# A change to a kernel

A Trainium2 kernel in raw Bass. Each change is traced through the code before it is run; then its result is given, and at the end why.

## The inputs

From the reference program:

~~~python
D_MODEL = 1024
BATCH = 1
SEQ = 1024
DEPTH = 1
HEAD_DIM = 64
Q_BLOCK = 128
CONV_WIDTH = 3
CONV_CH = 256
DSA_HEADS = 4
IDX_HEADS = 4
IDX_DIM = 64
DSA_TOPK_MAX = 256
FOX_HEADS = 4
SWA_HEADS = 4
SWA_KV_HEADS = 2
WINDOW = 128
N_BRANCH = 4
BRANCH_WIDTH = 256
D_FF = -(-8 * D_MODEL // (3 * 256)) * 256
RMS_EPS = 1e-6
N_MOD = 6
IN_SIZES = (
    CONV_CH, CONV_CH, CONV_CH,
    DSA_HEADS * HEAD_DIM, HEAD_DIM, HEAD_DIM,
    IDX_HEADS * IDX_DIM, IDX_DIM, IDX_HEADS,
    FOX_HEADS * HEAD_DIM, FOX_HEADS * HEAD_DIM, FOX_HEADS * HEAD_DIM, FOX_HEADS,
    SWA_HEADS * HEAD_DIM, SWA_KV_HEADS * HEAD_DIM, SWA_KV_HEADS * HEAD_DIM,
    N_BRANCH * D_MODEL,
)
IN_WIDTH = sum(IN_SIZES)
kernel_name = "hybrid_gated_parallel_mixers"
_drawn_inputs = setup_inputs
def setup_inputs(seed: int = 0) -> dict:
    key = jax.random.key(seed)
    ks = jax.random.split(key, 16)
    nrm = lambda k, shape, s: jax.random.normal(k, shape, jnp.float32) * s
    return {
        "x": nrm(ks[0], (BATCH, SEQ, D_MODEL), 1.0),
        "c": nrm(ks[1], (BATCH, D_MODEL), 1.0),
        "w_ada": nrm(ks[2], (DEPTH, D_MODEL, N_MOD * D_MODEL), 0.5 * D_MODEL ** -0.5),
        "b_ada": nrm(ks[3], (DEPTH, N_MOD * D_MODEL), 0.02),
        "norm_g": 1.0 + nrm(ks[4], (DEPTH, 4, D_MODEL), 0.05),
        "w_in": nrm(ks[5], (DEPTH, D_MODEL, IN_WIDTH), D_MODEL ** -0.5),
        "conv_w": nrm(ks[6], (DEPTH, CONV_WIDTH, CONV_CH), CONV_WIDTH ** -0.5),
        "fox_bias": 2.0 + nrm(ks[7], (DEPTH, FOX_HEADS), 0.5),
        "swa_sinks": nrm(ks[8], (DEPTH, SWA_HEADS), 0.5),
        "w_branch": nrm(ks[9], (DEPTH, N_BRANCH, BRANCH_WIDTH, D_MODEL), BRANCH_WIDTH ** -0.5),
        "w_o": nrm(ks[10], (DEPTH, D_MODEL, D_MODEL), D_MODEL ** -0.5),
        "w_gate": nrm(ks[11], (DEPTH, D_MODEL, D_FF), D_MODEL ** -0.5),
        "w_up": nrm(ks[12], (DEPTH, D_MODEL, D_FF), D_MODEL ** -0.5),
        "w_down": nrm(ks[13], (DEPTH, D_FF, D_MODEL), D_FF ** -0.5),
    }
def setup_inputs(seed=0):
    import zlib
    import numpy as np
    out = dict(_drawn_inputs(seed))
    spreads = {}
    factors = {'fox_bias': 2.905, 'swa_sinks': 8.0}
    for name, (base, spread) in spreads.items():
        noise = np.random.default_rng([zlib.crc32(name.encode()), seed]).standard_normal(out[name].shape)
        drawn = base * np.exp(spread * noise) if base else spread * noise
        out[name] = __import__('jax').numpy.asarray(drawn.astype(out[name].dtype))
    for name, factor in factors.items():
        out[name] = (out[name] * factor).astype(out[name].dtype)
    return out
~~~

## The kernel

This version passes the check below. Parts that the changes do not touch are left out, as marked.

~~~python
from contextlib import ExitStack, contextmanager
import concourse.bass as bass
from concourse import mybir
F32 = mybir.dt.float32
F32R = mybir.dt.float32r
BF16 = mybir.dt.bfloat16
ALU = mybir.AluOpType
ACT = mybir.ActivationFunctionType
P = 128
D = 1024
L = 1024
KT = D // P
TT = L // P
HALF = 512
HD = 64
HEADS = 4
BW = 256
BT = BW // P
FF = -(-8 * D // (3 * 256)) * 256
FT = FF // P
FG = FT // 2
TOPK = min(256, L // 4)
KB0 = TOPK // P
WINDOW = 128
EPS = 1e-6
SCORE_ROUNDS, SWA_ROUNDS = 4, (5, 7)
BIG = 1e30
TAKEN = -3e38
VD, VF, VS, VWI, VFF = 0, 64, 320, 448, 452
VN = 456
T_IDX, T_CONV, T_FOX, T_SWA, T_AFS = 0, 3, 9, 13, 16
T_DSA = T_AFS + 3 * KT
T_GD = T_DSA + 3
T_WO = T_GD + KT
T_WO2 = T_WO + KT
T_FFN = T_WO2 + KT
GT = (KT + BT) * P
FFN_AT = (0, 1, 3, 5)
FFN_AHEAD = ((1,), (2, 3), (4, 5), (6,))
U_FOX, U_SWA, U_DSA = 0, HEADS * TT, HEADS * TT + TT
O_FOX, O_SWA, O_DSA = 0, 2 * TT, 3 * TT
MIX0 = 1
class Order:
    def __init__(self, eng, sem):
        self.eng, self.sem, self.base, self.k = eng, sem, 0, 0
    def mark(self, ins):
        ins.then_inc(self.sem, 1)
        self.k += 1
    def wait(self):
        self.eng.wait_ge(self.sem, self.base + self.k)
    def then_wait(self, ins):
        self.mark(ins)
        self.wait()
    @contextmanager
    def loop(self, n, per):
        start = self.base + self.k
        with self.eng.Fori(0, n) as i:
            self.base, self.k = start + i * per, 0
            yield i
            assert self.k == per, (self.k, per)
        self.base, self.k = start + n * per, 0
def build(nc, x, w_z, w_v, w_gates, w_o, w_ffn, w_ada, cols, rows, per_head, consts, window_bias, distance, out):
    with ExitStack() as ctx:
        def sb(name, shape, dt=F32):
            return ctx.enter_context(nc.sbuf_tensor(name, shape, dt))
        def sem(name):
            return ctx.enter_context(nc.semaphore(name))
# ... lines 68 to 73 left out
        region_a = sb("region_a", [P, 8 * L])
# ... lines 75 to 98 left out
        ps = ctx.enter_context(nc.psum_tensor("ps", [P, 8, HALF], F32))
        ya_dram = nc.dram_tensor("ya_dram", (P, BT, L), F32, kind="Internal").ap()
        mix_dram = nc.dram_tensor("mix_dram", (P, KT, L), F32, kind="Internal").ap()
# ... lines 102 to 118 left out
        y_tok = [region_b[:, at:at + BW], diag[:, :, :].rearrange("p a n -> p (a n)")]
        raw_v = region_b[:, TT * VN:TT * VN + KT * VN]
        ada_raw = [region_b[:, i * D:(i + 1) * D] for i in range(3)]
        ada_sum2 = region_b[:, TT * VN:TT * VN + 4 * D].rearrange("p (c n) -> p c n", c=4)
        x1 = region_b[:, :].rearrange("p (t n) -> p t n", t=8)
        ada_sum1 = region_c[:, :].rearrange("p (c n) -> p c n", c=2)
        forget = ada_sum1
        y_s = region_c[:, :].rearrange("p (c n) -> p c n", c=BT)
        g_row = [region_c[:, 0:L], region_c[:, L:2 * L]]
# ... lines 128 to 131 left out
        def y_hi(buf):
            return y_t[:, buf, 0]
        def y_lo(buf):
            return y_t[:, buf, 1]
        vw = y_t[:, :, :, :, :].rearrange("p a b c n -> p (a b c n)")
        vw_hi_flat, vw_lo_flat = vw[:, 0:KT * VN], vw[:, 4 * L:4 * L + KT * VN]
        vw_hi, vw_lo = (v.rearrange("p (k n) -> p k n", k=KT) for v in (vw_hi_flat, vw_lo_flat))
        vw_half = [slice(i * KT // 2 * VN, (i + 1) * KT // 2 * VN) for i in range(2)]
        ys = [vw[:, i * L:(i + 1) * L] for i in range(8)]
        stacks = {T_IDX: ("q", (ys[0], ys[1]), region_c[:, 0:L]), T_IDX + 1: ("q", (ys[2], ys[3]), region_c[:, L:2 * L]),
# ... lines 142 to 150 left out
        rows_of = [slice(0, HD), slice(HD, P)]
        def lo_halves(T):
            return 2 * sum(t < T for t in stack_order)
        s_pack = sem("s_pack")
        s_rows = sem("s_rows")
        s_xt = [sem(f"s_xt{t}") for t in range(TT)]
        s_x = sem("s_x")
        s_ada = [sem(f"s_ada{i}") for i in range(3)]
        s_ada_used = sem("s_ada_used")
        s_raw = [sem("s_raw0"), sem("s_raw1")]
        s_rawv = sem("s_rawv")
        s_w_hi = sem("s_w_hi")
        s_w_lo = sem("s_w_lo")
        s_vw_hi = sem("s_vw_hi")
        s_vw_lo = sem("s_vw_lo")
        s_silu = sem("s_silu")
        s_mod = sem("s_mod")
        s_root = sem("s_root")
        s_norm = sem("s_norm")
        s_ht = sem("s_ht")
        s_hval = sem("s_hval")
        s_hval_act = sem("s_hval_act")
# ... lines 173 to 214 left out
        s_ot = sem("s_ot")
# ... lines 216 to 222 left out
        s_yf = sem("s_yf")
# ... lines 224 to 234 left out
        def group_of(u):
            kind, b, h = units[u]
            if kind == "fox":
                return O_FOX + h // 2 * TT + b, h % 2 == 0, h % 2 == 1
            if kind == "swa":
                return O_SWA + b, True, True
            return O_DSA + b, h == 0, h == HEADS - 1
        def group_bank(u):
            return ps[:, 2 + group_of(u)[0] % 2, :]
        def group_turned(u, y):
            kind, b, h = units[u]
            src = group_bank(u)[:, BW:2 * BW].rearrange("p (c n) -> p c n", c=BT)
            q = slice(b * P, (b + 1) * P)
            if kind == "fox":
                return y[:, h // 2, q], src[:, 0]
            return y[:, :, q], src
        def window_cols(ap, b):
            v = ap.rearrange("p (h n) -> p h n", h=HEADS)
            return v[:, :, P:2 * P] if b == 0 else v
        def logits_ps(u):
            return ps[:, 4 + 2 * (u % 2):6 + 2 * (u % 2), :].rearrange("p a n -> p (a n)")
        def z_dest(T, half):
            c = slice(half * HALF, (half + 1) * HALF)
            if T < T_FOX:
                return z[:, (0, 1, 2, 3, 0, 2)[T - T_CONV], c], 1.0
            if T < T_AFS:
                return z[:, T - T_SWA, c], HD ** -0.5 if T < T_SWA + 2 else 1.0
            assert False, T
        def wo_place(T):
            dt, half = (T - T_WO) % KT, int(T >= T_WO2)
            return dt, half, 6 * half + dt % 2
        def stack_scale(T):
            return HD ** -0.5 if stacks[T][0] == "q" and T >= T_FOX else 1.0
        def stack_parts(T):
            kind, hi, _ = stacks[T]
            return [(slice(0, P), hi[0])] if kind == "k" else list(zip(rows_of, hi))
        def score_units(n):
            every = [(b, h) for b in range(KB0, TT) for h in range(HEADS)]
            return [(i, *every[i]) for i in range(3 * n, min(3 * n + 3, len(every)))]
        def gate_tiles(T):
            return T_AFS <= T < T_DSA or T_GD <= T < T_WO
        def width(T):
            return GT if gate_tiles(T) else D
# ... lines 278 to 281 left out
        def _(sp):
            sp.dma_start(col_pack[:, :], cols).then_inc(s_pack, 16)
            sp.dma_start(head_pack[:, :], per_head).then_inc(s_pack, 16)
            sp.dma_start(const[:, :, :], consts).then_inc(s_pack, 16)
            def ada_load(n, chunk, k):
                if n >= 3:
                    sp.wait_ge(s_ada_used, n - 2)
                sp.dma_start(ada_raw[n % 3], w_ada[chunk, k]).then_inc(s_ada[n % 3], 16)
            def tile_load(T, src, i=0, step=0):
                if T >= 2:
                    sp.wait_ge(s_w_lo, T - 1 + i * step)
                sp.dma_start(raw[:, T % 2, 0:src.shape[-1]], src).then_inc(s_raw[T % 2], 16)
            def x_load(t):
                sp.dma_start(xs[:, t], x[t * P:(t + 1) * P, :]).then_inc(s_xt[t], 16)
            x_load(0)
            x_load(1)
            for chunk in range(2):
                for k in range(KT):
                    ada_load(chunk * KT + k, chunk, k)
                sp.dma_start(raw_v[:, vw_half[chunk]], w_v[:, vw_half[chunk]]).then_inc(s_rawv, 16)
            for t in range(2, TT):
                x_load(t)
            for T in range(T_AFS):
                tile_load(T, w_z[T])
                if T == T_FOX:
                    for ch in range(BT):
# ... lines 308 to 311 left out
            for j in range(2):
                tile_load(T_AFS + j, w_gates[j])
            sp.wait_ge(s_of, O_SWA)
            sp.wait_ge(s_ya_out, 16 * BT)
            for ch in range(BT):
                sp.dma_start(ya_back[:, ch], ya_dram[:, ch, :]).then_inc(s_ya_in, 16)
            with sp.Fori(0, 3 * KT // 2 - 1) as i:
                for j in range(2):
                    tile_load(T_AFS + 2 + j, w_gates[i * 2 + (2 + j)], i, 2)
            tile_load(T_DSA, w_z[T_AFS])
            tile_load(T_DSA + 1, w_z[T_AFS + 1])
            for dt in range(KT):
                sp.wait_ge(s_mix, MIX0 + 2 * (2 * KT + dt + 1))
                sp.dma_start(mix_dram[:, dt, :], z[:, dt]).then_inc(s_spill, 16)
            sp.dma_start(region_d[:, :], distance).then_inc(s_table, 16)
            tile_load(T_DSA + 2, w_z[T_AFS + 2])
            for j in range(2):
                tile_load(T_GD + j, w_gates[3 * KT + j])
            sp.wait_ge(s_of, O_DSA + TT)
            sp.wait_ge(s_spill, 16 * KT)
            for dt in range(KT):
                sp.dma_start(z[:, dt], mix_dram[:, dt, :]).then_inc(s_refill, 16)
            for k in range(KT):
                for j in range(4):
                    ada_load(2 * KT + 4 * k + j, 2 + j, k)
                T = T_GD + 2 + k
                tile_load(T, w_gates[3 * KT + T - T_GD] if T < T_WO else w_o[T - T_WO])
            sp.wait_ge(s_ada_used, 6 * KT)
            for j in range(2):
                sp.dma_start(ada_raw[1 + j], rows[j:j + 1, :].partition_broadcast(P)).then_inc(s_rows, 16)
                sp.dma_start(g_row[j], rows[2 + j:3 + j, :].partition_broadcast(P)).then_inc(s_rows, 16)
            for dt in range(2, 4):
                tile_load(T_WO + dt, w_o[dt])
            sp.wait_ge(s_mod, 4)
            for t in range(TT):
                sp.dma_start(x1[:, t], x[t * P:(t + 1) * P, :]).then_inc(s_x, 16)
            for T in range(T_WO + 4, T_FFN):
                tile_load(T, w_o[(T - T_WO) % KT])
            with sp.Fori(0, FG) as i:
                for j in range(6):
                    tile_load(T_FFN + j, w_ffn[i * 6 + j], i, 6)
            for t in range(TT):
                sp.wait_ge(s_final, t + 1)
                sp.dma_start(out[t * P:(t + 1) * P, :], x1[:, t]).then_inc(s_out, 16)
            sp.wait_ge(s_out, 16 * TT)
        @block.tensor
        def _(pe):
            def product(o, a_hi, a_lo, m_hi, m_lo, first, last):
                pe.matmul(o, a_hi, m_hi, start=first, stop=False)
                pe.matmul(o, a_hi, m_lo, start=False, stop=False)
                return pe.matmul(o, a_lo, m_hi, start=False, stop=last)
            def tile_half(o, slot, half, k0=0, n=KT, m_hi=h_hi, m_lo=h_lo, ready=None):
                for k in range(n):
                    if ready is not None:
                        pe.wait_ge(ready, k + 1)
                    w = slice((k0 + k) * P, (k0 + k + 1) * P)
                    c = slice(half * HALF, (half + 1) * HALF)
                    mm = product(o, w_t[:, slot, 0, w], w_t[:, slot, 1, w], m_hi[:, k, c], m_lo[:, k, c],
                                 k == 0, k == n - 1)
                return mm
            def turn_x(t):
                pe.wait_ge(s_norm, t + 1)
                if t >= 2:
                    pe.wait_ge(s_hval, 2 * (t - 1))
                for k in range(KT):
                    mm = pe.transpose(ps[:, 2 * (t % 2) + k // 4, (k % 4) * P:(k % 4 + 1) * P],
                                      xs[:, t, k * P:(k + 1) * P], ident)
                mm.then_inc(s_ht, 1)
            def norm_x1(t):
                pe.wait_ge(s_norm, TT + t + 1)
                pe.wait_ge(s_hval, 2 * TT + max(t - 1, 0))
                if t >= 2:
                    pe.wait_ge(s_hval_act, t - 1)
                for k in range(KT):
                    mm = pe.matmul(ps[:, 2 * (t % 2) + k // 4, (k % 4) * P:(k % 4 + 1) * P],
                                   x1[:, t, k * P:(k + 1) * P], diag[:, t % 2, :], start=True, stop=True)
                mm.then_inc(s_ht, 1)
            pe.wait_ge(s_pack, 48)
            for t in range(2):
                turn_x(t)
            for c in range(2):
                pe.wait_ge(s_ada_used, (c + 1) * KT)
                for k in range(KT):
                    mm = pe.matmul(ps[:, 5, c * KT + k:c * KT + k + 1], ada_sum1[:, c, k * P:(k + 1) * P],
                                   ones[:, 0:1], start=True, stop=True)
            mm.then_inc(s_mod, 1)
            def token_major(t):
                pe.wait_ge(s_h, 2 * (t + 1))
                if t >= 2:
                    pe.wait_ge(s_vn, t - 1)
                c = slice(t * P, (t + 1) * P)
                for k in range(KT):
                    if t == 0 and k == KT // 2:
                        pe.wait_ge(s_vw_lo, 2)
                    mm = product(ps[:, 4 + t % 2, 0:VN], h_hi[:, k, c], h_lo[:, k, c], vw_hi[:, k, :],
                                 vw_lo[:, k, :], k == 0, k == KT - 1)
                mm.then_inc(s_v, 1)
            pe.wait_ge(s_vw_lo, 1)
            pe.wait_ge(s_mod, 2)
            for t in range(2, TT):
                turn_x(t)
                token_major(t - 2)
            token_major(TT - 2)
            token_major(TT - 1)
            def z_half(T, half):
                e = 2 * T + half
                if half == 0:
                    pe.wait_ge(s_w_lo, T + 1)
                if e >= 2:
                    pe.wait_ge(s_zf, e - 1)
                if T - 1 in stacks:
                    pe.wait_ge(s_z_lo, lo_halves(T - 1) + half + 1)
                tile_half(ps[:, half, :], T % 2, half).then_inc(s_z, 1)
            def z_group(T0, n):
                for T in range(T0, T0 + n):
                    z_half(T, 0)
                    z_half(T, 1)
            def wo_tile(T):
                _, half, bank = wo_place(T)
                pe.wait_ge(s_w_lo, T + 1)
                pe.wait_ge(s_zf, 2 * (T - (T > T_WO)))
                tile_half(ps[:, bank, :], T % 2, half, ready=s_mix_lo if T == T_WO else None).then_inc(s_z, 2)
            def stack_product(o, Tq, Tk, head, q, k):
                i = head % 2
                _, keys, keys_lo = stacks[Tk]
                queries, hi_rows = stacks[Tq][1][i], rows_of[i]
                pe.matmul(o, queries[:, q], keys[i % len(keys)][:, k], start=True, stop=False)
                return pe.matmul(o, queries[hi_rows, q], keys_lo[hi_rows, k], start=False, stop=True)
# ... lines 440 to 457 left out
            def forget_sums(h0):
                for j in range(2):
                    pe.wait_ge(s_fu, h0 + j + 1)
                    if h0 == 0:
                        pe.wait_ge(s_relu, r)
                    for c in range(2):
                        mm = pe.matmul(ps[:, 4 + 2 * j + c, :], minus, lg[j][:, c * HALF:(c + 1) * HALF],
                                       start=True, stop=True)
                    mm.then_inc(s_fp, 1)
# ... lines 467 to 492 left out
            def turn(u):
                kind, b, h = units[u]
                pe.wait_ge(s_exp, u + 1)
                if u >= 1:
                    pe.wait_ge(s_pt, u)
                blocks = [2 * hh + c for hh in range(HEADS) for c in ((0, 1) if b else (1,))] \
                    if kind == "swa" else range(b + 1)
                for c in blocks:
                    mm = pe.transpose(ps[:, c // 4, (c % 4) * P:(c % 4 + 1) * P],
                                      lg[u % 2][:, c * P:(c + 1) * P], ident)
                mm.then_inc(s_t, 1)
# ... lines 504 to 522 left out
            def turn_out(u):
                g, _, last = group_of(u)
                if not last:
                    return
                pe.wait_ge(s_y_tok, g + 1)
                for c in range(1 if units[u][0] == "fox" else BT):
                    mm = pe.transpose(group_bank(u)[:, BW + c * P:BW + (c + 1) * P],
                                      y_tok[g % 2][:, c * P:(c + 1) * P], ident)
                mm.then_inc(s_turned, 1)
# ... lines 532 to 565 left out
            def gate_pairs(T0, buf):
                with pe.Fori(0, KT // 2) as i:
                    for j in range(2):
                        pe.wait_ge(s_w_lo, i * 2 + (T0 + j + 1))
                        for half in range(2):
                            pe.wait_ge(s_zf, i * 4 + (2 * (T0 + j) + half - 1))
                            slot = (T0 + j) % 2
                            tile_half(ps[:, half, :], slot, half)
                            tile_half(ps[:, 2 + half, :], slot, half, KT, BT, y_hi(buf), y_lo(buf)) \
                                .then_inc(s_z, 1)
# ... lines 576 to 589 left out
            for j, chunk in ((0, 0), (1, 3)):
                for c in range(2):
                    mm = pe.matmul(ps[:, 4 + 2 * j + c, :], ones, ada_sum2[:, chunk, c * HALF:(c + 1) * HALF],
                                   start=True, stop=True)
            pe.wait_ge(s_zf, 2 * T_WO)
            for c in range(2):
                for k in range(KT):
                    mm = pe.matmul(ps[:, 3, c * KT + k:c * KT + k + 1], ada_sum2[:, 1 + c, k * P:(k + 1) * P],
                                   ones[:, 0:1], start=True, stop=True)
            mm.then_inc(s_mod, 1)
            for T in range(T_WO, T_WO2):
                wo_tile(T)
            pe.wait_ge(s_mod, 4)
            def turn_o(t):
                if t >= 1:
                    pe.wait_ge(s_x1, t)
                for k in range(KT):
                    mm = pe.transpose(ps[:, 4 + k // 4, (k % 4) * P:(k % 4 + 1) * P],
                                      z[:, k, t * P:(t + 1) * P], ident)
                mm.then_inc(s_ot, 1)
            for dt in range(KT):
                wo_tile(T_WO2 + dt)
                if dt == 0:
                    pe.wait_ge(s_zf, 2 * T_WO2)
                if dt % 2 == 0:
                    turn_o(dt // 2)
                elif dt >= 3:
                    norm_x1((dt - 3) // 2)
            pe.wait_ge(s_zf, 2 * T_FFN)
            turn_o(TT // 2)
            for t in range(TT // 2 - 1, TT):
# ... lines 621 to 624 left out
            with pe.Fori(0, FG) as i:
                for j in range(4):
                    f, up = j // 2, j % 2
                    pe.wait_ge(s_w_lo, i * 6 + (T_FFN + FFN_AT[j] + 1))
                    for half in range(2):
                        if j == 0 and half == 1:
# ... lines 631 to 635 left out
                for q in range(2 * TT):
# ... lines 637 to 639 left out
                    if q == TT:
                        pe.wait_ge(s_a_lo, i * 4 + 4)
                    pe.wait_ge(s_yf, i * 16 + (q + 1))
                    for f in range(2):
                        tok = slice(t * P, (t + 1) * P)
# ... lines 645 to 649 left out
        def _(act):
            order = Order(act, act_order)
            def split_hi(T, i=0, step=0, n=None):
                act.wait_ge(s_raw[T % 2], 16 * (T // 2 + 1) + i * (8 * step))
                if T >= 2:
                    act.wait_ge(s_z, 2 * (T - 1) + i * (2 * step))
                n = n or width(T)
                act.activation(w_t[:, T % 2, 0, 0:n], raw[:, T % 2, 0:n], ACT.Copy).then_inc(s_w_hi, 1)
# ... lines 658 to 677 left out
            def z_group(T0, n):
                for T in range(T0, T0 + n):
                    z_half(T, 0)
                    z_half(T, 1)
            def h_hi_part(v):
                t, kh = (v // 2) % TT, v % 2
                if v < 2 * TT:
                    act.wait_ge(s_hval, v + 1)
                else:
                    act.wait_ge(s_hval_act if kh else s_hval, t + 1 + (0 if kh else 2 * TT))
                act.activation(h_hi[:, 4 * kh:4 * kh + 4, t * P:(t + 1) * P],
                               h_tmp[:, kh * HALF:(kh + 1) * HALF].rearrange("p (k n) -> p k n", k=4),
                               ACT.Copy).then_inc(s_h_hi, 1)
            def square_sum(src, col, squares):
                order.then_wait(act.activation(squares, src, ACT.Square, accum_out=stat[:, col:col + 1]))
            def banks(b):
                return ps[:, b:b + 2, :].rearrange("p a n -> p (a n)")
            def roots(c0, c1, s):
                act.activation(root[:, c0:c1], stat[:, c0:c1], ACT.Sqrt, scale=1.0 / D,
                               bias=eps[:, 0:1]).then_inc(s, 1)
            act.wait_ge(s_pack, 48)
            act.activation(silu_c[:, :], c_col, ACT.Silu).then_inc(s_silu, 1)
            act.wait_ge(s_mix, MIX0)
            def vw_hi_half(i):
                act.wait_ge(s_rawv, 16 * (i + 1))
                act.activation(vw_hi_flat[:, vw_half[i]], raw_v[:, vw_half[i]], ACT.Copy).then_inc(s_vw_hi, 1)
            def x_root(t):
                act.wait_ge(s_xt[t], 16)
                square_sum(xs[:, t], t, banks(6))
                roots(t, t + 1, s_root)
            def v_out(t):
                act.wait_ge(s_v, t + 1)
                act.activation(vn[:, t, :], ps[:, 4 + t % 2, 0:VN], ACT.Copy).then_inc(s_vn, 1)
# ... lines 711 to 739 left out
            def group_hi(u):
                g, _, last = group_of(u)
                if not last or units[u][0] == "swa":
                    return
                act.wait_ge(s_turned, g + 1)
                dst, src = group_turned(u, y_hi(1))
                act.activation(dst, src, ACT.Copy).then_inc(s_o_hi, 1)
# ... lines 747 to 790 left out
            def gate_pairs(T0, m0):
                with act.Fori(0, KT // 2) as i:
                    for j in range(2):
                        T = T0 + j
                        split_hi(T + 1, i, 2, GT)
                        for half in range(2):
                            act.wait_ge(s_z, i * 4 + (2 * T + half + 1))
                            act.wait_ge(s_mix, i * 4 + (MIX0 + m0 + 2 * j + half))
                            act.activation(sig, ps[:, half, :], ACT.Sigmoid)
                            act.activation(prj, ps[:, 2 + half, :], ACT.Copy).then_inc(s_zf, 1)
# ... lines 801 to 810 left out
            def wo_tile(T):
                split_hi(T + 1)
                dt, half, bank = wo_place(T)
                act.wait_ge(s_z, 2 * T + 2)
                act.activation(z[:, dt, half * HALF:(half + 1) * HALF], ps[:, bank, :], ACT.Copy).then_inc(s_zf, 2)
            def o_root(t):
                act.wait_ge(s_ot, t + 1)
                square_sum(banks(4), TT + t, ys[0])
                roots(TT + t, TT + t + 1, s_oroot)
            def x1_root(t):
                act.wait_ge(s_x1, t + 1)
                square_sum(x1[:, t], 2 * TT + t, ys[0])
                roots(2 * TT + t, 2 * TT + t + 1, s_root)
            def h_values(t):
                act.wait_ge(s_ht, TT + t + 1)
                act.wait_ge(s_h, 2 * (TT + t))
                for kk in range(KT // 2, KT):
                    ins = act.activation(h_tmp[:, kk * P:(kk + 1) * P],
                                         ps[:, 2 * (t % 2) + 1, (kk - KT // 2) * P:(kk - KT // 2 + 1) * P],
                                         ACT.Identity, scale=mod_col[:, 3, kk:kk + 1], bias=mod_col[:, 2, kk:kk + 1])
                ins.then_inc(s_hval_act, 1)
            def second_h(t):
                h_values(t)
                h_hi_part(2 * (TT + t))
                h_hi_part(2 * (TT + t) + 1)
# ... lines 836 to 852 left out
            def ffn_group(i, last):
                def split(m):
                    T = T_FFN + m
                    act.wait_ge(s_raw[T % 2], 16 * (T // 2 + 1) + i * 48)
                    if m in (2, 4):
                        dst = y_hi(1)[:, m // 2 - 1, :]
                    else:
                        j = {0: 0, 1: 1, 3: 2, 5: 3, 6: 4}[m]
                        act.wait_ge(s_z, i * 8 + (2 * (T_FFN + j) - 2))
                        dst = w_t[:, (T_FFN + j) % 2, 0, 0:D]
                    act.activation(dst, raw[:, T % 2, 0:D], ACT.Copy).then_inc(s_w_hi, 1)
                for j in range(4):
                    for m in FFN_AHEAD[j]:
                        if m < 6 or not last:
                            split(m)
                    f, up = j // 2, j % 2
                    for half in range(2):
                        n = 2 * f + half
                        c = slice(half * HALF, (half + 1) * HALF)
                        if up:
                            act.wait_ge(s_a, i * 4 + (n + 1))
                            act.activation(y_hi(0)[:, f, c], act2[half], ACT.Copy).then_inc(s_a_hi, 1)
                        else:
                            act.wait_ge(s_z, i * 8 + (2 * (T_FFN + j) + half + 1))
                            if n == 0:
                                act.wait_ge(s_h, 4 * TT)
                            if f:
                                act.wait_ge(s_a_lo, i * 4 + (half + 1))
                            act.activation(act2[half], ps[:, half, :], ACT.Silu).then_inc(s_silu2, 1)
# ... lines 882 to 884 left out
            for t in range(TT):
                act.wait_ge(s_yf, 4 + 16 * (FG - 1) + 2 * (t + 1))
                square_sum(z[:, t], t, banks(0))
                roots(t, t + 1, s_yroot)
        @block.gpsimd
        def _(pool):
            order = Order(pool, pool_order)
            pool.memset(eps[:, :], EPS).then_inc(s_mix, 1)
            def split_lo(T, i=0, step=0, n=None):
                n = n or width(T)
                pool.wait_ge(s_w_hi, T + 1 + i * step)
                pool.tensor_tensor(w_t[:, T % 2, 1, 0:n], raw[:, T % 2, 0:n],
                                   w_t[:, T % 2, 0, 0:n].bitcast(F32), ALU.subtract).then_inc(s_w_lo, 1)
            def h_lo_part(v):
                pool.wait_ge(s_h_hi, v + 1)
                t, kh = (v // 2) % TT, v % 2
                at = (slice(None), slice(4 * kh, 4 * kh + 4), slice(t * P, (t + 1) * P))
                pool.tensor_tensor(h_lo[at], h_tmp[:, kh * HALF:(kh + 1) * HALF].rearrange("p (k n) -> p k n", k=4),
                                   h_hi[at].bitcast(F32), ALU.subtract).then_inc(s_h, 1)
            for i, part in enumerate(vw_half):
                pool.wait_ge(s_vw_hi, i + 1)
                pool.tensor_tensor(vw_lo_flat[:, part], raw_v[:, part], vw_hi_flat[:, part].bitcast(F32),
                                   ALU.subtract).then_inc(s_vw_lo, 1)
            for t in range(TT):
                h_lo_part(2 * t)
                h_lo_part(2 * t + 1)
                if t == 2:
                    split_lo(0)
            def stack_moves(T):
                kind, hi, lo = stacks[T]
                if kind == "q":
                    pool.wait_ge(s_z_lo, lo_halves(T) + 2)
                else:
                    pool.wait_ge(s_zf, 2 * T + 2)
                for i in range(2):
                    src = (lo if kind == "q" else hi[i])[rows_of[i]]
                    pool.dma_start(hi[i][rows_of[1 - i]], src).then_inc(s_moved[T], 16)
# ... lines 922 to 925 left out
            def gate_pairs(T0, first):
                with order.loop(KT // 2, 0 if first else 4) as i:
                    for j in range(2):
                        T = T0 + j
# ... lines 930 to 939 left out
            pool.wait_ge(s_ya_hi, 1)
            pool.tensor_tensor(y_lo(0), ya_back[:, :, :], y_hi(0).bitcast(F32), ALU.subtract).then_inc(s_ya, 1)
            gate_pairs(T_AFS, True)
            pool.wait_ge(s_ys_hi, 1)
            pool.tensor_tensor(y_lo(0), y_s, y_hi(0).bitcast(F32), ALU.subtract).then_inc(s_ys, 1)
            pool.wait_ge(s_mix, MIX0 + 2 * KT)
            gate_pairs(T_AFS + KT, False)
# ... lines 947 to 953 left out
            gate_pairs(T_GD, False)
            for T in range(T_WO, T_FFN):
                split_lo(T + 1)
                dt = T - T_WO2
                if dt >= 3 and dt % 2:
                    for v in range(dt - 3, dt - 1):
                        h_lo_part(2 * TT + v)
            for v in range(2 * TT + KT - 2, 4 * TT):
                h_lo_part(v)
            pool.wait_ge(s_ot, TT)
            for q in range(4):
                pool.memset(region_a[:, q * 2 * L:(q + 1) * 2 * L], 0.0).then_inc(s_yf, 1)
            def ffn_group(i, last):
                def split(m):
                    T = T_FFN + m
                    pool.wait_ge(s_w_hi, i * 6 + (T + 1))
                    if m in (2, 4):
                        hi, lo = y_hi(1)[:, m // 2 - 1, :], y_lo(1)[:, m // 2 - 1, :]
                    else:
                        slot = (T_FFN + {0: 0, 1: 1, 3: 2, 5: 3, 6: 4}[m]) % 2
                        hi, lo = w_t[:, slot, 0, 0:D], w_t[:, slot, 1, 0:D]
                    pool.tensor_tensor(lo, raw[:, T % 2, 0:D], hi.bitcast(F32), ALU.subtract).then_inc(s_w_lo, 1)
                for j in range(4):
                    for m in FFN_AHEAD[j]:
                        if m < 6 or not last:
                            split(m)
                    for half in range(2) if j in (1, 3) else ():
                        f = j // 2
                        c = slice(half * HALF, (half + 1) * HALF)
                        pool.wait_ge(s_a_hi, i * 4 + (2 * f + half + 1))
                        pool.tensor_tensor(y_lo(0)[:, f, c], act2[half], y_hi(0)[:, f, c].bitcast(F32),
                                           ALU.subtract).then_inc(s_a_lo, 1)
            with pool.Fori(0, FG - 1) as i:
                ffn_group(i, False)
            ffn_group(FG - 1, True)
            for t in range(TT):
                pool.wait_ge(s_y_norm, t + 1)
                pool.tensor_tensor(x1[:, t], x1[:, t], z[:, t], ALU.add).then_inc(s_final, 1)
        @block.vector
        def _(dve):
# ... lines 994 to 996 left out
            order.mark(dve.tensor_copy(tri_b[:, :], tri))
            def ada(n, k, dst):
                dve.wait_ge(s_ada[n % 3], 16 * (n // 3 + 1))
                src, s = ada_raw[n % 3], silu_c[:, k:k + 1]
                if k == 0:
                    ins = dve.tensor_scalar(dst, src, s, None, ALU.mult)
                else:
                    dve.wait_ge(s_ada_used, n - (0 if n < 2 * KT else 3))
                    ins = dve.scalar_tensor_tensor(dst, src, s, dst, ALU.mult, ALU.add)
                ins.then_inc(s_ada_used, 1)
            def normed_x(t):
                dve.wait_ge(s_root, t + 1)
                order.then_wait(dve.reciprocal(rstd[:, t:t + 1], root[:, t:t + 1]))
                dve.tensor_scalar(xs[:, t], xs[:, t], rstd[:, t:t + 1], None, ALU.mult).then_inc(s_norm, 1)
            dve.wait_ge(s_silu, 1)
            for k in range(KT):
                ada(k, k, ada_sum1[:, 0])
            normed_x(0)
            normed_x(1)
            for k in range(KT):
                ada(KT + k, k, ada_sum1[:, 1])
            def mod_columns(at, i, g):
                dve.tensor_tensor(mod_col[:, i, :], at[:, 0:KT], bias_col[i], ALU.add)
                order.then_wait(dve.tensor_tensor(mod_col[:, i + 1, :], at[:, KT:2 * KT], bias_col[i + 1], ALU.add))
                return dve.scalar_tensor_tensor(mod_col[:, i + 1, :], mod_col[:, i + 1, :], 1.0, g, ALU.add, ALU.mult)
            dve.wait_ge(s_mod, 1)
            mod_columns(ps[:, 5, :], 0, g0_col).then_inc(s_mod, 1)
            dve.wait_ge(s_mod, 2)
            def make_diag(t, col):
                if t >= 2:
                    dve.wait_ge(s_ht, TT + t - 1)
                dve.tensor_scalar(diag[:, t % 2, :], ident, rstd[:, col:col + 1], None, ALU.mult) \
                   .then_inc(s_norm, 1)
            def h_values(count, i):
                dve.wait_ge(s_ht, count + 1)
                for kh in range(2 if count < TT else 1):
                    v = 2 * count + kh
                    if v >= 2:
                        dve.wait_ge(s_h, v - 1)
                    for k in range(4):
                        kk = 4 * kh + k
                        ins = dve.tensor_scalar(h_tmp[:, kk * P:(kk + 1) * P],
                                                ps[:, 2 * (count % 2) + kh, k * P:(k + 1) * P],
                                                mod_col[:, i + 1, kk:kk + 1], mod_col[:, i, kk:kk + 1],
                                                ALU.mult, ALU.add)
                    ins.then_inc(s_hval, 1)
            for t in range(TT):
                h_values(t, 0)
                if t + 2 < TT:
                    normed_x(t + 2)
            dve.wait_ge(s_vn, TT)
            f3, fa, fe = (lf[:, i, :].rearrange("p (t h) -> p t h", t=TT) for i in (0, 1, 2))
            order.then_wait(dve.tensor_tensor(f3, vn[:, :, VFF:VFF + HEADS],
                                              fox_b.unsqueeze(1).broadcast_to((P, TT, HEADS)), ALU.add))
            dve.scalar_tensor_tensor(lf[:, 1, :], lf[:, 0, :], -1.0, lf[:, 0, :], ALU.mult, ALU.max) \
               .then_inc(s_fabs, 1)
            dve.wait_ge(s_fln, 1)
            order.then_wait(dve.scalar_tensor_tensor(lf[:, 2, :], lf[:, 0, :], 0.0, lf[:, 1, :], ALU.min,
                                                     ALU.subtract))
            def stack_lo_half(T, half):
                lo = stacks[T][2]
                c = slice(half * HALF, (half + 1) * HALF)
                dve.wait_ge(s_zf, 2 * T + half + 1)
                if T == T_FOX + 1 and half == 0:
                    dve.wait_ge(s_moved[T_FOX], 32)
                for rows_, hi in stack_parts(T):
                    ins = dve.scalar_tensor_tensor(lo[rows_, c], ps[rows_, half, :], stack_scale(T),
                                                   hi[rows_, c].bitcast(F32), ALU.mult, ALU.subtract)
                ins.then_inc(s_z_lo, 1)
            def stack_lo(T):
                for half in range(2):
                    stack_lo_half(T, half)
            for T in range(T_IDX, T_CONV):
                stack_lo(T)
            def top_k(blocks, n):
                order.wait()
                for b in blocks:
                    rounds_done[b] += n
                with dve.Fori(0, n):
                    for i, b in enumerate(blocks):
                        dve.max(top8[:, i, :], sc_at[b])
                    dve.drain()
                    for i, b in enumerate(blocks):
                        dve.match_replace(sc_at[b], top8[:, i, :], sc_at[b], TAKEN)
                    dve.drain()
# ... lines 1082 to 1113 left out
            def forget_spread(h0):
                for j in range(2):
                    spread = lg[j].rearrange("p (t n) -> p t n", t=TT)
                    dve.tensor_tensor(spread, upper.unsqueeze(1).broadcast_to((P, TT, P)),
                                      fe[:, :, h0 + j:h0 + j + 1].broadcast_to((P, TT, P)), ALU.mult) \
                       .then_inc(s_fu, 1)
# ... lines 1120 to 1133 left out
            def dsa_bias(u):
                _, b, h = units[u]
                n = (b + 1) * P
                slope = 2.0 ** -(HEADS + 1 + h)
                dist = region_d[:, L - n:L]
                if b < KB0:
                    order.mark(dve.tensor_scalar(spare[:, 0:n], dist, slope, None, ALU.mult))
                else:
                    order.mark(dve.scalar_tensor_tensor(spare[:, 0:n], dist, slope, sc_at[b], ALU.mult, ALU.add))
# ... lines 1143 to 1158 left out
            def group_lo(u):
# ... lines 1160 to 1167 left out
                else:
                    dve.wait_ge(s_o_hi, (g if kind == "fox" else g - TT) + 1)
                    dst, src = group_turned(u, y_lo(1))
                    hi, _ = group_turned(u, y_hi(1))
                    dve.tensor_tensor(dst, src, hi.bitcast(F32), ALU.subtract).then_inc(s_of, 1)
            def biased(u):
                kind, b, h = units[u]
# ... lines 1175 to 1241 left out
            for k in range(KT):
                for j in range(4):
                    ada(2 * KT + 4 * k + j, k, ada_sum2[:, j])
            for dt in range(KT):
                dve.wait_ge(s_mix_hi, dt + 1)
                dve.tensor_tensor(h_lo[:, dt], z[:, dt], h_hi[:, dt].bitcast(F32), ALU.subtract).then_inc(s_mix_lo, 1)
            dve.wait_ge(s_rows, 64)
            dve.wait_ge(s_mod, 3)
            for j in range(2):
                sums = ps[:, 4 + 2 * j:6 + 2 * j, :].rearrange("p a n -> p (a n)")
                order.then_wait(dve.tensor_tensor(ada_raw[1 + j], sums, ada_raw[1 + j], ALU.add))
                order.mark(dve.tensor_tensor(g_row[j], ada_raw[1 + j], g_row[j], ALU.mult))
            mod_columns(ps[:, 3, :], 2, g2_col).then_inc(s_mod, 1)
            dve.wait_ge(s_mod, 4)
            dve.wait_ge(s_x, 16 * TT)
            o = ps[:, 4:6, :].rearrange("p a n -> p (a n)")
            for t in range(TT + 1):
                if t < TT:
                    dve.wait_ge(s_oroot, t + 1)
                    c = TT + t
                    order.then_wait(dve.reciprocal(rstd[:, c:c + 1], root[:, c:c + 1]))
                    order.then_wait(dve.scalar_tensor_tensor(o, o, rstd[:, c:c + 1], g_row[0], ALU.mult, ALU.mult))
                    dve.tensor_tensor(x1[:, t], o, x1[:, t], ALU.add).then_inc(s_x1, 1)
                if t >= 1:
                    h_values(TT + t - 1, 2)
                if t < TT:
                    dve.wait_ge(s_root, TT + t + 1)
                    c = 2 * TT + t
                    order.then_wait(dve.reciprocal(rstd[:, c:c + 1], root[:, c:c + 1]))
                    make_diag(t, c)
            dve.wait_ge(s_yf, 4)
            def y_norm(t):
                dve.wait_ge(s_yroot, t + 1)
                order.then_wait(dve.reciprocal(rstd[:, t:t + 1], root[:, t:t + 1]))
                dve.scalar_tensor_tensor(z[:, t], z[:, t], rstd[:, t:t + 1], g_row[1], ALU.mult, ALU.mult) \
                   .then_inc(s_y_norm, 1)
            def ffn_group(i, last):
                for f in range(2):
                    for half in range(2):
                        n = 2 * f + half
                        dve.wait_ge(s_silu2, i * 4 + (n + 1))
                        dve.wait_ge(s_z, i * 8 + (2 * (T_FFN + 2 * f + 1) + half + 1))
                        dve.tensor_tensor(act2[half], ps[:, 2 + half, :], act2[half], ALU.mult).then_inc(s_a, 1)
                for q in range(2 * TT):
                    t, c = q // 2, q % 2
                    dst = z[:, t, c * HALF:(c + 1) * HALF]
                    dve.wait_ge(s_y, i * 16 + (q + 1))
                    dve.tensor_tensor(dst, ps[:, 4 + q % 4, :], dst, ALU.add).then_inc(s_yf, 1)
                    if last and c and t >= 1:
                        y_norm(t - 1)
# ... lines 1292 to 1295 left out
def _host():
    import numpy as np
    i, j = np.arange(P)[:, None], np.arange(P)[None, :]
    f = np.float32
    consts = np.stack([(i == j).astype(f), np.where(j <= i, 0, -BIG).astype(f), (i <= j).astype(f),
                       np.ones((P, P), f), -np.ones((P, P), f)], 1)
    j = np.arange(2 * P)[None, :]
    dist = i - j + P
    window = np.stack([np.where((dist >= 0) & (dist < WINDOW), -(2.0 ** -(h + 1)) * dist, -BIG)
                       for h in range(HEADS)], 1).astype(f).reshape(P, HEADS * 2 * P)
    distance = -(i + (L - P) - np.arange(L)[None, :]).astype(f)
    return consts, window, distance
def kernel(x, c, w_ada, b_ada, norm_g, w_in, conv_w, fox_bias, swa_sinks, w_branch, w_o, w_gate, w_up, w_down):
# ... lines 1309 to 1311 left out
    x, c, w_ada, b_ada, norm_g, w_in, conv_w, fox_bias, swa_sinks, w_branch, w_o, w_gate, w_up, w_down = (
        np.asarray(a) for a in (x, c, w_ada, b_ada, norm_g, w_in, conv_w, fox_bias, swa_sinks, w_branch, w_o,
                                w_gate, w_up, w_down))
    w_in, w_ada, b_ada, norm_g = w_in[0], w_ada[0], b_ada[0], norm_g[0]
    w_branch, w_o, w_gate, w_up, w_down = w_branch[0], w_o[0], w_gate[0], w_up[0], w_down[0]
# ... lines 1317 to 1319 left out
    def span(a, n=P):
        return list(range(a, a + n))
    def tile(w, columns):
        return w[:, columns].reshape(-1, P, len(columns)).transpose(1, 0, 2).reshape(P, -1)
# ... lines 1324 to 1331 left out
    w_v = tile(w_in, span(d_v, 64) + span(f_v, 256) + span(s_v, 128) + span(d_wi, 4) + span(f_f, 4))
# ... lines 1333 to 1346 left out
    def column(v):
        return v.reshape(KT, P).T
# ... lines 1349 to 1360 left out
    for name, a in feeds.items():
        a = np.ascontiguousarray(a)
        arrays[f"in_{name}"] = a
        args[name] = nc.dram_tensor(f"in_{name}", a.shape, mybir.dt.from_np(a.dtype), kind="ExternalInput").ap()
    args["out"] = nc.dram_tensor("out", (L, D), F32, kind="ExternalOutput").ap()
# ... lines 1366 to 1369 left out
~~~

## The check

Each version is built for the chip and then run in the instruction-level simulator with its race detector on. The run must end, and the outputs must be finite and agree with the reference within bounds. A version can fail by a data race, a semaphore race, a deadlock, NaN or inf, wrong values, a read of memory that it has not written, or a refusal by the build. The simulator fills memory that was never written with NaN and refuses most reads of bytes that still belong to an earlier tile. The race detector takes semaphore waits and drains, with what follows from them, as order. Queue order serves between TensorE's matmuls and transposes, except in the row-tile case below; on another engine it does not order a compute instruction's write after an earlier compute instruction's read, whatever the distance. It also counts as data races, when nothing orders them, two engines on one PSUM bank and 32-partition quadrant, reads included; two matmuls from different row tiles of one tiling mode into one bank and quadrant; and two Pool instructions in which different Q7 cores both read or both write the same 16 partitions, the cores being counted from each operand's start partition. A wait on an engine's compute instruction covers its earlier compute instructions. Most reads of SBUF or PSUM bytes last written under another tensor's name are refused, padding included.

## Change 1, to the kernel above

~~~diff
--- before.py
+++ after.py
@@ -154,15 +154,14 @@
         s_pack = sem("s_pack")
         s_rows = sem("s_rows")
         s_xt = [sem(f"s_xt{t}") for t in range(TT)]
-        s_x = sem("s_x")
         s_ada = [sem(f"s_ada{i}") for i in range(3)]
         s_ada_used = sem("s_ada_used")
         s_raw = [sem("s_raw0"), sem("s_raw1")]
-        s_rawv = sem("s_rawv")
+        s_rawv = [sem("s_rawv0"), sem("s_rawv1")]
         s_w_hi = sem("s_w_hi")
         s_w_lo = sem("s_w_lo")
         s_vw_hi = sem("s_vw_hi")
-        s_vw_lo = sem("s_vw_lo")
+        s_vw_lo = [sem("s_vw_lo0"), sem("s_vw_lo1")]
         s_silu = sem("s_silu")
         s_mod = sem("s_mod")
         s_root = sem("s_root")
@@ -293,12 +292,13 @@
                 sp.dma_start(raw[:, T % 2, 0:src.shape[-1]], src).then_inc(s_raw[T % 2], 16)
             def x_load(t):
                 sp.dma_start(xs[:, t], x[t * P:(t + 1) * P, :]).then_inc(s_xt[t], 16)
-            x_load(0)
-            x_load(1)
             for chunk in range(2):
                 for k in range(KT):
                     ada_load(chunk * KT + k, chunk, k)
-                sp.dma_start(raw_v[:, vw_half[chunk]], w_v[:, vw_half[chunk]]).then_inc(s_rawv, 16)
+            x_load(0)
+            x_load(1)
+            for part, s in zip(vw_half, s_rawv):
+                sp.dma_start(raw_v[:, part], w_v[:, part]).then_inc(s, 16)
             for t in range(2, TT):
                 x_load(t)
             for T in range(T_AFS):
@@ -340,13 +340,12 @@
             for j in range(2):
                 sp.dma_start(ada_raw[1 + j], rows[j:j + 1, :].partition_broadcast(P)).then_inc(s_rows, 16)
                 sp.dma_start(g_row[j], rows[2 + j:3 + j, :].partition_broadcast(P)).then_inc(s_rows, 16)
-            for dt in range(2, 4):
-                tile_load(T_WO + dt, w_o[dt])
-            sp.wait_ge(s_mod, 4)
-            for t in range(TT):
-                sp.dma_start(x1[:, t], x[t * P:(t + 1) * P, :]).then_inc(s_x, 16)
-            for T in range(T_WO + 4, T_FFN):
+            for T in range(T_WO + 2, T_FFN):
                 tile_load(T, w_o[(T - T_WO) % KT])
+                if T == T_WO + 4:
+                    sp.wait_ge(s_mod, 4)
+                for t in range(2 * (T - T_WO - 4), 2 * (T - T_WO - 3)) if T_WO + 4 <= T < T_WO2 else ():
+                    sp.dma_start(x1[:, t], x[t * P:(t + 1) * P, :]).then_inc(s_xt[t], 16)
             with sp.Fori(0, FG) as i:
                 for j in range(6):
                     tile_load(T_FFN + j, w_ffn[i * 6 + j], i, 6)
@@ -387,8 +386,6 @@
                                    x1[:, t, k * P:(k + 1) * P], diag[:, t % 2, :], start=True, stop=True)
                 mm.then_inc(s_ht, 1)
             pe.wait_ge(s_pack, 48)
-            for t in range(2):
-                turn_x(t)
             for c in range(2):
                 pe.wait_ge(s_ada_used, (c + 1) * KT)
                 for k in range(KT):
@@ -402,11 +399,13 @@
                 c = slice(t * P, (t + 1) * P)
                 for k in range(KT):
                     if t == 0 and k == KT // 2:
-                        pe.wait_ge(s_vw_lo, 2)
+                        pe.wait_ge(s_vw_lo[1], 1)
                     mm = product(ps[:, 4 + t % 2, 0:VN], h_hi[:, k, c], h_lo[:, k, c], vw_hi[:, k, :],
                                  vw_lo[:, k, :], k == 0, k == KT - 1)
                 mm.then_inc(s_v, 1)
-            pe.wait_ge(s_vw_lo, 1)
+            for t in range(2):
+                turn_x(t)
+            pe.wait_ge(s_vw_lo[0], 1)
             pe.wait_ge(s_mod, 2)
             for t in range(2, TT):
                 turn_x(t)
@@ -699,7 +698,7 @@
             act.activation(silu_c[:, :], c_col, ACT.Silu).then_inc(s_silu, 1)
             act.wait_ge(s_mix, MIX0)
             def vw_hi_half(i):
-                act.wait_ge(s_rawv, 16 * (i + 1))
+                act.wait_ge(s_rawv[i], 16)
                 act.activation(vw_hi_flat[:, vw_half[i]], raw_v[:, vw_half[i]], ACT.Copy).then_inc(s_vw_hi, 1)
             def x_root(t):
                 act.wait_ge(s_xt[t], 16)
@@ -901,10 +900,10 @@
                 at = (slice(None), slice(4 * kh, 4 * kh + 4), slice(t * P, (t + 1) * P))
                 pool.tensor_tensor(h_lo[at], h_tmp[:, kh * HALF:(kh + 1) * HALF].rearrange("p (k n) -> p k n", k=4),
                                    h_hi[at].bitcast(F32), ALU.subtract).then_inc(s_h, 1)
-            for i, part in enumerate(vw_half):
-                pool.wait_ge(s_vw_hi, i + 1)
-                pool.tensor_tensor(vw_lo_flat[:, part], raw_v[:, part], vw_hi_flat[:, part].bitcast(F32),
-                                   ALU.subtract).then_inc(s_vw_lo, 1)
+            part = vw_half[0]
+            pool.wait_ge(s_vw_hi, 1)
+            pool.tensor_tensor(vw_lo_flat[:, part], raw_v[:, part], vw_hi_flat[:, part].bitcast(F32),
+                               ALU.subtract).then_inc(s_vw_lo[0], 1)
             for t in range(TT):
                 h_lo_part(2 * t)
                 h_lo_part(2 * t + 1)
@@ -960,9 +959,6 @@
                         h_lo_part(2 * TT + v)
             for v in range(2 * TT + KT - 2, 4 * TT):
                 h_lo_part(v)
-            pool.wait_ge(s_ot, TT)
-            for q in range(4):
-                pool.memset(region_a[:, q * 2 * L:(q + 1) * 2 * L], 0.0).then_inc(s_yf, 1)
             def ffn_group(i, last):
                 def split(m):
                     T = T_FFN + m
@@ -1009,12 +1005,10 @@
                 order.then_wait(dve.reciprocal(rstd[:, t:t + 1], root[:, t:t + 1]))
                 dve.tensor_scalar(xs[:, t], xs[:, t], rstd[:, t:t + 1], None, ALU.mult).then_inc(s_norm, 1)
             dve.wait_ge(s_silu, 1)
-            for k in range(KT):
-                ada(k, k, ada_sum1[:, 0])
+            for chunk in range(2):
+                for k in range(KT):
+                    ada(chunk * KT + k, k, ada_sum1[:, chunk])
             normed_x(0)
-            normed_x(1)
-            for k in range(KT):
-                ada(KT + k, k, ada_sum1[:, 1])
             def mod_columns(at, i, g):
                 dve.tensor_tensor(mod_col[:, i, :], at[:, 0:KT], bias_col[i], ALU.add)
                 order.then_wait(dve.tensor_tensor(mod_col[:, i + 1, :], at[:, KT:2 * KT], bias_col[i + 1], ALU.add))
@@ -1040,8 +1034,14 @@
                                                 mod_col[:, i + 1, kk:kk + 1], mod_col[:, i, kk:kk + 1],
                                                 ALU.mult, ALU.add)
                     ins.then_inc(s_hval, 1)
+            normed_x(1)
             for t in range(TT):
                 h_values(t, 0)
+                if t == 0:
+                    part = vw_half[1]
+                    dve.wait_ge(s_vw_hi, 2)
+                    dve.tensor_tensor(vw_lo_flat[:, part], raw_v[:, part], vw_hi_flat[:, part].bitcast(F32),
+                                      ALU.subtract).then_inc(s_vw_lo[1], 1)
                 if t + 2 < TT:
                     normed_x(t + 2)
             dve.wait_ge(s_vn, TT)
@@ -1253,11 +1253,11 @@
                 order.mark(dve.tensor_tensor(g_row[j], ada_raw[1 + j], g_row[j], ALU.mult))
             mod_columns(ps[:, 3, :], 2, g2_col).then_inc(s_mod, 1)
             dve.wait_ge(s_mod, 4)
-            dve.wait_ge(s_x, 16 * TT)
             o = ps[:, 4:6, :].rearrange("p a n -> p (a n)")
             for t in range(TT + 1):
                 if t < TT:
                     dve.wait_ge(s_oroot, t + 1)
+                    dve.wait_ge(s_xt[t], 32)
                     c = TT + t
                     order.then_wait(dve.reciprocal(rstd[:, c:c + 1], root[:, c:c + 1]))
                     order.then_wait(dve.scalar_tensor_tensor(o, o, rstd[:, c:c + 1], g_row[0], ALU.mult, ALU.mult))
@@ -1269,6 +1269,9 @@
                     c = 2 * TT + t
                     order.then_wait(dve.reciprocal(rstd[:, c:c + 1], root[:, c:c + 1]))
                     make_diag(t, c)
+            dve.wait_ge(s_ot, TT)
+            for q in range(4):
+                dve.memset(region_a[:, q * 2 * L:(q + 1) * 2 * L], 0.0).then_inc(s_yf, 1)
             dve.wait_ge(s_yf, 4)
             def y_norm(t):
                 dve.wait_ge(s_yroot, t + 1)
~~~

### Trace

1. Hunks in order.
- Semaphores: `s_x` removed; `s_rawv` and `s_vw_lo` become pairs.
- SP start: all 16 `ada_load`s first, then `x_load(0)`, `x_load(1)`, then both `raw_v` halves, each on its own semaphore.
- SP late: `x1[:, t]` loads go two at a time behind tiles `T_WO+4..T_WO+7` and increment `s_xt[t]`.
- PE: `turn_x(0..1)` (banks 0–3) move after the bank 5 matmuls; waits become `s_vw_lo[0]`, `s_vw_lo[1]`.
- ACT: `vw_hi_half` waits on `s_rawv[i]` at 16.
- Pool: only low half 0 of `vw`; the `region_a` memsets and `wait_ge(s_ot, TT)` leave.
- DVE: 16 `ada` in a row, `normed_x(0)`, `mod_columns`, `normed_x(1)`; low half 1 of `vw` after `h_values(0, 0)`.
- DVE late: per-tile wait on `s_xt[t]` at 32; the memsets of `region_a` arrive, incrementing `s_yf`.

2. Does `raw_v` now overlap the ada buffers? `ada_raw` covers `region_b` columns 0..3071. `raw_v` starts at `TT*VN` = 3648 and ends at 7296. They are disjoint. `ada_load(n)` for n ≥ 3 waits `s_ada_used >= n-2`, meaning ada n−3, the same slot's reader, is done: n=3 needs 1, n=15 needs 13. DVE needs `s_silu`, `s_ada` and its own earlier `s_ada_used` increments for these, so SP reaches `x_load(0)`. The two `raw_v` DMAs are now in flight together. The Trainium skill, "DMA: Bandwidth & Descriptors", warns that two DMAs in flight on one semaphore can fill each other's count; `s_rawv[i]` at 16 has one DMA each, which avoids it.

3. Is there a cycle at the start? DVE: ada 0..15 bring `s_ada_used` to 16; `normed_x(0)` waits `s_root >= 1` from ACT `x_root(0)`, which waits `s_xt[0]`. PE needs only `s_pack` 48 and `s_ada_used` 8 and 16 to make `s_mod` 1. DVE makes `s_mod` 2, then `normed_x(1)` needs `s_root >= 2`. PE `turn_x(0)` needs `s_norm` 1, `turn_x(1)` needs 2; both precede `h_values(0, 0)` in DVE's queue. After it DVE waits `s_vw_hi >= 2` before it produces `s_hval` 3 and 4. ACT's call order of `vw_hi_half`, `x_root`, `h_hi_part`, `v_out` is in the left-out lines 711 to 739. What is printed: `vw_hi_half(1)` waits only on its DMA, and `token_major(0)` already needed its result, so it precedes `v_out(0)`. On PE, `turn_x(2)` waits `s_norm >= 3`, given by `normed_x(2)` right after the new subtract; `token_major(0)` then finds `s_vw_lo[1]` at 1. No printed wait forms a cycle.

4. Banks at the start. Bank 5 is read by DVE `mod_columns` after `dve.wait_ge(s_mod, 1)`. Its next writer is `token_major(1)`, behind `pe.wait_ge(s_mod, 2)`. `turn_x(0)` writes banks 0–1 while DVE reads bank 5 and ACT squares into banks 6–7; `turn_x(1)` writes banks 2–3. `h_values(0, 0)` reads banks 0–1 after `s_ht >= 1`. No bank is shared between engines unordered.

5. The new DVE subtract. Half 1 is columns 1824..3647 of `vw_lo_flat`, `raw_v`, `vw_hi_flat`, all SBUF and starting at partition 0, so one quadrant start. It reads `vw_hi_flat` after `s_vw_hi >= 2`; ACT alone increments that semaphore, and that increment follows `act.wait_ge(s_rawv[1], 16)`, which also orders the `raw_v` read. DVE already writes views of `y_t` in `group_lo` with `hi.bitcast(F32)`, and `tensor_tensor` with two SBUF inputs is a VectorE form. PE reads k = 4..7 (columns 4·456 = 1824 on) after `s_vw_lo[1] >= 1`, and k = 0..3 after `s_vw_lo[0] >= 1`. Neighbours on DVE write `h_tmp` and `xs[:, 2]`, other tensors. Among the later writes to `region_b`, `vn` writes of `TT*VN` columns end at 3648 if placed at the front (definition left out), and `ada_sum2`, on `raw_v` bytes, is written by DVE after waits that descend from `s_v`, which follows `s_vw_lo[1]`.

6. `s_xt[t]` reuse: can 32 be met wrongly? The first DMA gives 16 and ACT waits at 16. The second DMA is issued after `sp.wait_ge(s_mod, 4)`. `s_mod` 4 comes from DVE, after `normed_x(t)`, after `s_root >= t+1`, after ACT's wait. The second increment is ordered behind the first wait, and 32 needs both DMAs whole.

7. Late loads by hand. T = `T_WO+4`: `range(0, 2)`; `+5`: 2, 3; `+6`: 4, 5; `+7`: `range(6, 8)`. All eight tiles load once. `x1` overwrites `region_b`, holding `ada_raw` and `ada_sum2`. PE's reads of `ada_sum2` end with `s_mod` 3. DVE's last `ada_raw[1 + j]` read precedes the `mod_columns` instruction that gives `s_mod` 4, and a wait covers that engine's earlier instructions. The wait at `T == T_WO + 4` comes before any `x1` DMA.

8. Does SP now block before `s_mod` 4? `tile_load(T_WO+4)` waits `s_w_lo >= T_WO+3`, from `split_lo(T_WO+2)`, after `split_hi(T_WO+2)`, which waits `s_z >= 2*T_WO+2`, PE's `wo_tile(T_WO)`. That needs `s_mix_lo`, which DVE gives before its `s_mod` 3 wait, and DVE needs only `s_rows` and `s_mod` 3 to reach 4. Tile `+7` needs `wo_tile(T_WO+4)`, whose tile is already loaded. None depends on `s_x1`, so the chain runs.

9. Readers of `x1[:, t]`. DVE's add follows `dve.wait_ge(s_xt[t], 32)`. ACT `x1_root` waits `s_x1 >= t+1`. PE `norm_x1` waits `s_norm >= TT+t+1`, from `make_diag`, after `s_root`, after `s_x1`. The removed `s_x` wait is replaced tile by tile.

10. The memsets on DVE. Which earlier accesses to `region_a` did Pool's position cover? Pool waited `s_ot >= 8` and came after `h_lo_part(4*TT - 1)`, whose wait on `s_h_hi` covered ACT's earlier work. DVE keeps `wait_ge(s_ot, TT)`, covering PE's reads in `turn_o` and the earlier `wo_tile`s. ACT's writes of `z` are behind `pe.wait_ge(s_zf, 2 * T_FFN)`, which precedes `turn_o(4)`, so they are covered through `s_ot`. DVE's own read `z[:, dt]` gave `s_mix_lo`, awaited by PE in `wo_tile(T_WO)`, hence also behind `s_ot` 8. Pool's `split_lo` instructions up to `split_lo(T_FFN - 1)` are behind `s_w_lo` waits on PE. What is no longer covered is `h_hi_part` and `h_lo_part` of the last tile, touching `h_tmp`, `h_hi`, `h_lo`. `region_a` is 8·L columns, the size of `z` with eight rows of L; the definitions are left out, and the FFN reads `h_hi` while accumulating into the zeroed `z`, so `h` cannot share it.

11. `s_yf` counts. The memsets give 1..4, then `dve.wait_ge(s_yf, 4)` orders the first add after them. PE waits `i*16 + q + 1`, ACT `4 + 16*(FG-1) + 2*(t+1)`; totals are unchanged and DVE is now the sole incrementer. The four ranges of 2048 columns are disjoint. `s_ot` 8 was already implied by `s_oroot >= 8` in the loop, so no stall arises. Pool's `ffn_group` loses the `s_ot` wait; its writes go to `w_t` and `y_lo`, each behind `s_w_hi` or `s_a_hi` from ACT, whose queue has passed `o_root(7)` or the `s_z` waits as before, and PE's `turn_o` touches neither.

12. No fault follows from the printed lines. The riskiest new accesses are the `region_a` memsets, closed by `dve.wait_ge(s_ot, TT)`, and the `x1` DMAs, closed by `sp.wait_ge(s_mod, 4)`. The residual risk is a cycle through ACT's unprinted start order at `dve.wait_ge(s_vw_hi, 2)`. The version is expected to pass.

Verdict before the run: it passes the check (chance of passing: 77 in 100).

### Result

The version passed the check.

## Why change 1 passed

A near version failed with a semaphore race:

~~~text
SemaphoreRace: Activation (I-4792) waits for semaphore $116 s_rawv >= 16, which can be met by SP (I-88) (incremented it to 16) and also by SP (I-89) (incremented it to 32): on hardware the wait may pass after either.
~~~

From that version to this one:

~~~diff
--- before.py
+++ after.py
@@ -158,10 +158,9 @@
         s_ada_used = sem("s_ada_used")
         s_raw = [sem("s_raw0"), sem("s_raw1")]
-        s_rawv = sem("s_rawv")
+        s_rawv = [sem("s_rawv0"), sem("s_rawv1")]
         s_w_hi = sem("s_w_hi")
         s_w_lo = sem("s_w_lo")
         s_vw_hi = sem("s_vw_hi")
-        s_vw_lo = sem("s_vw_lo")
-        s_vw_lo2 = sem("s_vw_lo2")
+        s_vw_lo = [sem("s_vw_lo0"), sem("s_vw_lo1")]
         s_silu = sem("s_silu")
         s_mod = sem("s_mod")
@@ -299,6 +298,6 @@
             x_load(0)
             x_load(1)
-            for part in vw_half:
-                sp.dma_start(raw_v[:, part], w_v[:, part]).then_inc(s_rawv, 16)
+            for part, s in zip(vw_half, s_rawv):
+                sp.dma_start(raw_v[:, part], w_v[:, part]).then_inc(s, 16)
             for t in range(2, TT):
                 x_load(t)
@@ -401,5 +400,5 @@
                 for k in range(KT):
                     if t == 0 and k == KT // 2:
-                        pe.wait_ge(s_vw_lo2, 1)
+                        pe.wait_ge(s_vw_lo[1], 1)
                     mm = product(ps[:, 4 + t % 2, 0:VN], h_hi[:, k, c], h_lo[:, k, c], vw_hi[:, k, :],
                                  vw_lo[:, k, :], k == 0, k == KT - 1)
@@ -407,5 +406,5 @@
             for t in range(2):
                 turn_x(t)
-            pe.wait_ge(s_vw_lo, 1)
+            pe.wait_ge(s_vw_lo[0], 1)
             pe.wait_ge(s_mod, 2)
             for t in range(2, TT):
@@ -700,5 +699,5 @@
             act.wait_ge(s_mix, MIX0)
             def vw_hi_half(i):
-                act.wait_ge(s_rawv, 16 * (i + 1))
+                act.wait_ge(s_rawv[i], 16)
                 act.activation(vw_hi_flat[:, vw_half[i]], raw_v[:, vw_half[i]], ACT.Copy).then_inc(s_vw_hi, 1)
             def x_root(t):
@@ -905,5 +904,5 @@
             pool.wait_ge(s_vw_hi, 1)
             pool.tensor_tensor(vw_lo_flat[:, part], raw_v[:, part], vw_hi_flat[:, part].bitcast(F32),
-                               ALU.subtract).then_inc(s_vw_lo, 1)
+                               ALU.subtract).then_inc(s_vw_lo[0], 1)
             for t in range(TT):
                 h_lo_part(2 * t)
@@ -1043,5 +1042,5 @@
                     dve.wait_ge(s_vw_hi, 2)
                     dve.tensor_tensor(vw_lo_flat[:, part], raw_v[:, part], vw_hi_flat[:, part].bitcast(F32),
-                                      ALU.subtract).then_inc(s_vw_lo2, 1)
+                                      ALU.subtract).then_inc(s_vw_lo[1], 1)
                 if t + 2 < TT:
                     normed_x(t + 2)
~~~

The weakest place was the load of `raw_v`. The change issues both halves back to back, so two DMAs are in flight at once. The near version sent both increments to one semaphore, `then_inc(s_rawv, 16)`, and ACT waited with `act.wait_ge(s_rawv, 16 * (i + 1))`. Its message says the wait of I-4792 for `s_rawv >= 16` can be met by SP I-88 or SP I-89, the two `raw_v` halves, the only loads that increment it. If the second half fills the count, `vw_hi_half(0)` copies columns 0..1823 before they land.

The rule comes from the message and agrees with the Trainium skill, "DMA: Bandwidth & Descriptors": completion is not FIFO per issuing engine, and two DMAs in flight on one semaphore can fill each other's count.

This version uses `zip(vw_half, s_rawv)` and `act.wait_ge(s_rawv[i], 16)`, so each wait has one possible source. The original kernel also shared `s_rawv`, but between its two loads stood `ada_load` waits up to `s_ada_used >= 13`. Those from `s_ada_used >= 9` on follow `normed_x(1)` and ACT's `s_root` increments; whether that orders the second load behind ACT's first wait is not settled by the printed lines, since ACT's call order is not printed. No chip run of either version is given.

The trace in hindsight. Step 2 decided it: it saw both `raw_v` DMAs in flight and closed the risk with one semaphore per half, the fault the near version shows.

Step 8 miscounts: "Tile `+7` needs `wo_tile(T_WO+4)`". It waits `s_w_lo >= T_WO+6`, from `split_lo(T_WO+5)`, after `split_hi(T_WO+5)`, which waits `s_z >= 2*(T_WO+4)`, reached by `wo_tile(T_WO+3)`. ACT's queue order adds nothing later. The conclusion holds.

Step 10 names too little as "no longer covered": DVE's last `h_values` waits only `s_h >= 29`, so on the printed lines `h_lo_part(29)`, the second half of tile 6, is not covered either. It touches only `h_tmp`, `h_hi` and `h_lo`, so the step's conclusion stands.

Steps 3, 5 and 10 rested on left-out lines: ACT's start order, the place of `vn`, and what shares `region_a`. The pass settles them for the simulator: no cycle at `dve.wait_ge(s_vw_hi, 2)` and no race on the memsets.

To carry over. When a reordering brings two DMAs that increment one semaphore next to each other, check every wait below their combined count: it needs one semaphore per DMA, or a wait that orders the second issue behind the first wait or behind the first DMA's full increment.
